# A change to a kernel

A Trainium2 kernel in raw Bass. Each change is traced through the code before it is run; then its result is given, and at the end why.

## The inputs

From the reference program:

~~~python
D_MODEL = 1024
BATCH = 1
SEQ = 512
DEPTH = 2
DEC_BATCH = 8
DEC_SEQ = 1
PAST_LEN = 1024
PAGE_SIZE = 128
ROPE_THETA = 10000.0
LN_EPS = 1e-5
NEG_INF = -1e30
ALPHA = (2 * DEPTH) ** 0.25
BETA = (8 * DEPTH) ** -0.25
N_EVEN = (DEPTH + 1) // 2
N_ODD = DEPTH // 2
WINDOW = 128
SWA_HEADS = 8
SWA_KV_HEADS = 2
SWA_HEAD_DIM = 64
SWA_GROUP = SWA_HEADS // SWA_KV_HEADS
RET_HEADS = 8
RET_DK = 64
RET_DV = 64
RET_CHUNK = 128
SWA_Q_W = SWA_HEADS * SWA_HEAD_DIM
SWA_KV_W = SWA_KV_HEADS * SWA_HEAD_DIM
RET_QK_W = RET_HEADS * RET_DK
RET_V_W = RET_HEADS * RET_DV
EVEN_SPLITS = (SWA_Q_W, SWA_KV_W, SWA_KV_W, RET_QK_W, RET_QK_W, RET_V_W, RET_V_W)
EVEN_IN_W = SWA_Q_W + 2 * SWA_KV_W + 2 * RET_QK_W + 2 * RET_V_W
EVEN_OUT_W = SWA_Q_W + RET_V_W
MLA_HEADS = 8
MLA_Q_RANK = 256
MLA_KV_RANK = 128
MLA_NOPE = 64
MLA_ROPE = 32
MLA_V = 64
MLA_IN_W = MLA_Q_RANK + MLA_KV_RANK + MLA_ROPE
MLA_ROW_W = MLA_KV_RANK + MLA_ROPE
Q_BLOCK = 128
N_MEM = 256
MEM_HEADS = 4
MOE_TOP_K = 2
~~~

The reference program's inputs, by name, type and shape:

~~~text
x_prompt: float32 [1, 512, 1024]
x_sample: float32 [8, 1, 1024]
mem_prompt: float32 [1, 256, 1024]
cache_swa_k: float32 [1, 8, 128, 2, 64]
cache_swa_v: float32 [1, 8, 128, 2, 64]
state_ret: float32 [1, 8, 8, 64, 64]
cache_mla: float32 [1, 80, 128, 160]
page_table: int32 [8, 8]
cache_mem_k: float32 [2, 8, 256, 4, 64]
cache_mem_v: float32 [2, 8, 256, 4, 64]
w_in_even: float32 [1, 1024, 2816]
swa_sink: float32 [1, 8]
ret_gn_g: float32 [1, 512]
ret_gn_b: float32 [1, 512]
w_out_even: float32 [1, 1024, 1024]
w_in_odd: float32 [1, 1024, 416]
mla_q_norm: float32 [1, 256]
mla_kv_norm: float32 [1, 128]
w_uq: float32 [1, 256, 768]
w_uk: float32 [1, 128, 8, 64]
w_uv: float32 [1, 128, 8, 64]
w_out_odd: float32 [1, 512, 1024]
w_mem_q: float32 [2, 1024, 256]
w_mem_k: float32 [2, 1024, 256]
w_mem_v: float32 [2, 1024, 256]
w_mem_o: float32 [2, 256, 1024]
moe_w_group: float32 [2, 1024, 4]
moe_b_group: float32 [2, 4]
moe_w_router: float32 [2, 1024, 16]
moe_b_router: float32 [2, 16]
moe_w_in: float32 [2, 16, 1024, 512]
moe_w_out: float32 [2, 16, 256, 1024]
ln_g: float32 [2, 3, 1024]
ln_b: float32 [2, 3, 1024]
~~~

## The kernel

This version passes the check below. Parts that the changes do not touch are left out, as marked.

~~~python
from contextlib import ExitStack
import numpy as np
import concourse.bass as bass
from concourse import mybir
F32 = mybir.dt.float32
I32 = mybir.dt.int32
U32 = mybir.dt.uint32
ALU = mybir.AluOpType
ACT = mybir.ActivationFunctionType
AX = mybir.AxisListType
P = 128
D = 1024
KD = D // P
SEQ = 512
DB = 8
T = SEQ + DB
# ... lines 17 to 27 left out
SLOTS = 5
ARENA = 20944
PIECE = 2048
EXTRA_SLOTS = 4
LATE_SLOTS = 2
ALL_SLOTS = SLOTS + EXTRA_SLOTS + LATE_SLOTS
GROUP = 32
CAP = 3 * GROUP
SPILL = 2 * T // (CAP + 1)
BLOCKS_M = NE * CAP // P
NB = BLOCKS_M + SPILL
SCATTERED = (BLOCKS_M, BLOCKS_M - 2)
PER_SPILL = ((4, 5), (9, 11))
# ... lines 41 to 47 stand in the diff
    f = np.float32
    pos = np.concatenate([np.arange(SEQ), np.full(DB, PAST)]).astype(f)
    inv64 = (f(10000.0) ** (-np.arange(0, 64, 2, dtype=f) / f(64))).astype(f)
    ang = (pos[None, :] * inv64[:, None]).astype(f)
    cos, sin = np.cos(ang).astype(f), np.sin(ang).astype(f)
    cos_f = np.tile(cos, (4, 1))
    sin_f = np.concatenate([-sin, sin, -sin, sin], 0)
    inv32 = (f(10000.0) ** (-np.arange(0, 32, 2, dtype=f) / f(32))).astype(f)
    ang2 = (pos[:, None] * inv32[None, :]).astype(f)
    c2, s2 = np.cos(ang2).astype(f), np.sin(ang2).astype(f)
    tab = np.zeros((NT * P, 64), f)
    tab[:T] = np.concatenate([c2, c2, -s2, s2], 1)
    rope_t = tab.reshape(NT, P, 64).transpose(1, 0, 2)
    q = np.arange(P)[:, None]
    s = np.arange(2 * P)[None, :]
    band = np.where((q + P - s >= 0) & (q + P - s < P), 0.0, NEG).astype(f)
    h = np.arange(8, dtype=f)
    lg = np.log1p(-np.exp2(f(-5.0) - h)).astype(f)
    by_bank = [0, 2, 4, 6, 1, 3, 5, 7]
    i = np.arange(P, dtype=f)
    diff = i[None, :] - i[:, None]
    decay = np.where(diff[:, None, :] >= 0,
                     np.exp(np.maximum(diff, 0)[:, None, :] * lg[None, :, None]), 0.0) * 0.125
    hp = (2 * np.arange(4)[None, :] + (np.arange(P) // 64)[:, None])
    qdec = np.exp((i[None, None, :] + 1) * lg[hp][:, :, None])
    kdec = np.exp((P - 1 - i)[:, None] * lg[None, :]) * 0.125
    sdec = np.exp(P * lg[hp])
# ... lines 75 to 81 stand in the diff
    token = 4 * np.arange(2)[None, :, None] + np.arange(P)[:, None, None] // 32
    small[:, OWN:OWN + 16] = np.where(token == np.arange(DB)[None, None, :], 0.0, NEG).reshape(P, 16)
    small[:8, 24:32] = vmask
    small[:, 32:36] = iota4
    small[:, 36:44] = -0.5
    small[:, IOTA:IOTA + P] = i
# ... lines 88 to 93 stand in the diff
    route[:, 0] = i[:, None] < i[None, :]
    route[:, 1] = 1.0
    before = np.arange(NE)[None, :] < np.arange(NE)[:, None]
    route[:, 2:4] = before.reshape(1, 2, P)
    return {
        "c_ident": np.eye(P, dtype=f),
        "c_cos": cos_f.astype(f), "c_sin": sin_f.astype(f),
        "c_rope": np.ascontiguousarray(rope_t, f),
        "c_band": band,
        "c_decay": np.ascontiguousarray(decay.astype(f)[:, by_bank]), "c_qdec": qdec.astype(f), "c_small": small,
        "c_route": route, "c_zeros": np.zeros((P, D), f),
# ... lines 105 to 108 left out
def sliding_steps(n):
    out = [("S", 0), ("S", 1), ("W", 0)]
    for i in range(n):
        out += [("T", i)] + ([("S", i + 2)] if i + 2 < n else []) + [("W", i + 1), ("O", i)]
    return out
def latent_steps(n):
    out = [("S", 0), ("S", 1)]
    for i in range(n):
        out += ([("S", i + 2)] if i + 2 < n else []) + [("T", i)] + ([("O", i - 1)] if i else [])
    return out + [("O", n - 1)]
SWA_WEAVE = [[("qr", 1)], [("qr", 2)], [("qr", 3)], [("kr", 0)], [("kr", 1)], [("kr", 2)], [("kr", 3)],
             [("vr", 0)], []]
SWA_SAMPLE = [("kwT",), ("vr", 1), ("swS",), ("g", 0), ("swR",), ("g", 1), ("vgs",), ("swT",), ("swO",)]
# ... lines 122 to 143 stand in the diff
    if name in ("skT", "retG", "sU", "sO", "sOt"):
        return (name, *rest)
    return (*norm_of.get(name, (name, l)), *rest)
PAGE_PE = keys("""pcT.0 pcT.1 pcT.2 pcT.3 pcT.4 pS.0 pcT.5 row.0 pcT.6 pcT.7 pS.1 row.1 pT.0 pTn.0 pT.1 pTn.1 pO.0 pO.1 pOt""")
PAGE_ACT = keys("""pcT.1 pcT.3 pcT.5 pcT.6 exp.0 exp.1 pT.0 pTn.0 pT.1 pTn.1 pO.0 pO.1""")
PAGE_DVE = keys("""pcT.0 pcT.2 pcT.4 max.0 pcT.7 scale.0 max.1 scale.1""")
# ... lines 150 to 203 left out
def decoder_step(nc, io, outs):
# ... lines 205 to 209 left out
    W = []
# ... lines 211 to 219 left out
    for i, last in enumerate(ein_last):
# ... lines 221 to 226 left out
    for l in range(DEPTH):
# ... lines 228 to 246 left out
        for e in range(NE):
            first, last = first_block(e), last_block(e)
# ... lines 249 to 260 left out
    for n, (name, src, shape, last) in enumerate(W):
# ... lines 262 to 266 left out
        before = held.setdefault(slot, [])
# ... lines 268 to 271 left out
    with ExitStack() as ctx:
        def sb(name, shape, dt=F32):
            return ctx.enter_context(nc.sbuf_tensor(name, shape, dt))
# ... lines 275 to 277 left out
        ring = sb("ring", [P, SLOTS, PIECE])
        x = sb("x", [P, NT, D])
        xT = sb("xT", [P, KD, T])
        oT = xT
        ident = sb("ident", [P, P])
        cosf = sb("cosf", [P, T])
        sinf = sb("sinf", [P, T])
        rope_t = sb("rope_t", [P, NT, 64])
# ... lines 286 to 292 stand in the diff
        slot_dest = sb("slot_dest", [P, NB], U32)
        spill = sb("spill", [1, 1 + SPILL], I32)
        lnb = sb("lnb", [P, 2, D])
        mkT = sb("mkT", [P, DEPTH, 2, 256])
        mv = sb("mv", [P, DEPTH, 2, 256])
        wr = sb("wr", [P, DEPTH, KD, 32])
        rb = sb("rb", [P, DEPTH, 20])
        ptab = sb("ptab", [1, 64], I32)
        pbuf = sb("pbuf", [P, 2, 1024])
        pT = sb("pT", [P, 2, 1024])
        rowmax = sb("rowmax", [P, 2, 4])
        negmax = sb("negmax", [P, 2, 4])
        rowsum = sb("rowsum", [P, 2, 4])
        sinke = sb("sinke", [P, 2, 4])
        sinkb = sb("sinkb", [P, 8])
        sinkr = sb("sinkr", [64, 1])
        st = sb("st", [P, 32])
# ... lines 310 to 315 left out
        at = [0]
        def part(*dims, at0=None):
            n = int(np.prod(dims))
            o = at[0] if at0 is None else at0
            if at0 is None:
                at[0] += n
                assert at[0] <= ARENA, at[0]
            v = arena[:, o:o + n]
            names = "abcde"[:len(dims)]
            if len(dims) > 1:
                v = v.rearrange("p (" + " ".join(names) + ") -> p " + " ".join(names),
                                **{c: d for c, d in zip(names, dims)})
            return v
        qaT = part(4, T)
        kaD = part(2, T)
        qrT = part(4, T)
        krT = part(4, T)
        v_tok = part(NT, 640)
        g_s = part(NT, 512)
# ... lines 335 to 343 stand in the diff
        gng = lnb[:, :, 0:512]
        mk = (part(2, 256, at0=4 * T), cosf[:, 0:512].rearrange("p (a b) -> p a b", a=2))
        Kw = part(8, P)
        Vw = part(8, P)
        early_ln = part(2, D, at0=at[0] - 16 * P)
        early_ln_end = at[0]
        ka_tok = part(P)
        ks_tok = part(512)
# ... lines 352 to 354 left out
        soT = part(4, 8)
        o_swa = (lnb[:, :, 512:1024], part(2, 512))
        o_swa_s = part(4, 8)
        qas = soT
        Ss = pT[:, :, :].rearrange("p a (b c) -> p (a b c)", b=2).rearrange("p (b j e) -> p b j e", b=8, j=4)
        mem_tok = pbuf
        memF = (part(KD, 256, at0=0), pT[:, :, :].rearrange("p a (k q) -> p (a k) q", q=256))
        at[0] = 0
# ... lines 363 to 371 left out
        at[0] = 0
# ... lines 373 to 392 left out
        ex = part(2, 256)
# ... lines 394 to 407 left out
        at[0] = 0
# ... lines 409 to 433 left out
        krp = part(16, P, at0=qn_at)
        srow = [part(1032, at0=0), part(1032, at0=qr_at - 512)]
        pTn = part(2, P, at0=1032)
        ctx_row = part(2, P, at0=1288)
        qr_rep = part(8, P, at0=768)
        pTp = pT[:, :, :].rearrange("p a (g r) -> p a g r", g=NPAGE)
# ... lines 440 to 446 stand in the diff
                 "x_out", "x_stored", "half_hidden", "q_wide_zero", "q_wide_ready", "states_out", "tokens_ready", "sq_done", "qrS_zero", "oin_ready", "qrtok_ready"]
        s = {n: sem(n) for n in names}
        pair_full = [sem(f"pair_full{i}") for i in range(4)]
# ... lines 450 to 460 left out
        def pair(key):
            return PS[:, J[key] % 4, :]
        def full(eng, key):
            n = J[key]
            eng.wait_ge(pair_full[n % 4], n // 4 + 1)
        def free(ins, key):
            ins.then_inc(pair_free[J[key] % 4], 1)
# ... lines 468 to 475 left out
        def wview(name):
# ... lines 477 to 481 left out
            elif slot < SLOTS + EXTRA_SLOTS:
                at_ = ARENA - (SLOTS + EXTRA_SLOTS - slot) * PIECE
                v = arena[:, at_:at_ + size]
            else:
                at_ = (slot - SLOTS - EXTRA_SLOTS) * PIECE
# ... lines 487 to 522 left out
        def _(sp):
# ... lines 524 to 529 left out
            def released(n):
                last = W[n][3]
                if last[0] == "moeH half":
                    sp.wait_ge(s["half_hidden"], BLOCKS_M * last[1] + last[2] + 1)
                else:
                    full(sp, last)
            def load_piece(n):
                name, src, shape, last = W[n]
# ... lines 538 to 542 left out
                elif slot >= SLOTS:
# ... lines 544 to 548 left out
                    sp.wait_ge(s["states_out"], 16 * 2 * (DB + 1))
# ... lines 550 to 576 left out
            def memory_cache(l):
# ... lines 578 to 580 left out
                else:
                    full(sp, ("sO",))
                    sp.wait_ge(s["stores_out"], 1)
                    for par in range(2):
                        for b in range(DB):
                            sp.dma_start(ret_s[0, b].rearrange("(j t) k e -> t k j e", t=2)[par],
                                         Ss[par * 64:par * 64 + 64, b, :, :]).then_inc(s["states_out"], 16)
# ... lines 588 to 591 left out
                if l == 0:
                    sp.wait_ge(s["gated_ready"], 5)
# ... lines 594 to 615 left out
        def _(pool):
# ... lines 617 to 626 left out
            def power(v):
                n_rstd[0] += 1
                pool.wait_ge(s["var_ready"], n_rstd[0])
                pool.tensor_tensor(v, v, small[0:v.shape[0], 36:36 + v.shape[1]], ALU.pow).then_inc(s["rstd_ready"], 1)
            def gains(i, t):
                if t == 0:
                    pool.wait_ge(s["ln_in"], 32 * (i + 1))
                    if i % 3 == 1:
                        pool.wait_ge(s["x_out"], 16 * NT * (i // 3 + 1))
                        pool.tensor_scalar(lnb[:, :, :], lnb[:, :, :], ALPHA, None, ALU.mult).then_inc(s["pool_step"], 1)
                        step[0] += 1
                        pool.wait_ge(s["pool_step"], step[0])
                full(pool, ("xT", i, t))
                r = ROWS[t]
                pool.tensor_tensor(x[0:r, t, :], x[0:r, t, :], lnb[0:r, 0, :], ALU.mult).then_inc(s["pool_step"], 1)
                step[0] += 1
                pool.wait_ge(s["pool_step"], step[0])
# ... lines 644 to 748 left out
            for par in range(2):
                for b in range(DB):
                    load(Ss[par * 64:par * 64 + 64, b, :, :],
                         io["state_ret"][0, b].rearrange("(j t) k e -> t k j e", t=2)[par], "state_in")
            pool.wait_ge(s["rope_done"], 14)
            pool.wait_ge(s["const_in"], 16 * 5)
            for n in range(1, 4):
                if n > 1:
                    full(pool, ("retO", n - 1))
                pool.tensor_tensor(qd, qrT[:, :, tile_cols(n)], qdec[:, :, :], ALU.mult).then_inc(s["qd_ready"], 1)
                power(st[:, 16:24])
            power(st[:, 16:24])
            pool.wait_ge(s["qd_ready"], 3)
            load(route[:, :, :], io["c_route"], "route_in")
            pool.wait_ge(s["stored"], 16 * n_stored[0])
# ... lines 764 to 772 stand in the diff
            for key in MEM_POOL:
                steps[key[0]](*key[1:])
                if key == ("vm", 3):
                    pool.wait_ge(s["stored"], 16 * n_stored[0])
                    pool.nop().then_inc(s["stores_out"], 1)
            for l in range(DEPTH):
                if l == 1:
# ... lines 780 to 784 left out
                    for b in range(SP_REQUESTS, DB):
# ... lines 786 to 803 left out
        def _(pe):
            def open_(key):
                n = J[key]
                if n >= 4:
                    pe.wait_ge(pair_free[n % 4], n // 4)
                return PS[:, n % 4, :]
            def close(mm, key):
                mm.then_inc(pair_full[J[key] % 4], 1)
# ... lines 812 to 820 left out
            def quarter(q):
                return {"tile_position": (0, 96)} if q == 3 else {}
# ... lines 823 to 855 left out
            def attention(kind, score, apply, order, between=None):
                steps = {**attention_steps(kind, score, apply), "W": between}
# ... lines 858 to 1004 left out
            steps = {"kwT": window_keys, "swS": window_scores, "swR": window_rows,
# ... lines 1006 to 1013 left out
            def ret_gated(n):
# ... lines 1015 to 1017 left out
                pe.wait_ge(s["gated_ready"], n + 1)
# ... lines 1019 to 1021 left out
            for n in range(4):
# ... lines 1023 to 1044 left out
                if n:
                    taken(pe, ("retU", n - 1))
                    pe.wait_ge(s["qd_ready"], n)
# ... lines 1048 to 1053 left out
                key = ("retU", n)
                o = open_(key)
                taken(pe, ("retK", n))
                for c in range(4):
                    mm = pe.matmul(o[:, c * P:c * P + P], kd[:, c * P:c * P + P], v_tok[:, n, 128 + c * P:256 + c * P],
# ... lines 1059 to 1061 left out
                    memory_steps[step[0]](*step[1:])
                if n:
                    ret_gated(n - 1)
            def sample_keys():
# ... lines 1066 to 1098 stand in the diff
                    return qmT[:, k, tile_cols(t)]
                if i or k >= 4:
                    return oT[:, k, tile_cols(t)]
                return o_swa[k // 2][:, k % 2, tile_cols(t)] if t < 4 else o_swa_s[:, k, :]
            def out_proj(i, t, pieces, last):
                taken(pe, last)
                key = ("y", i, t)
                o = open_(key)
                if t == NT - 1:
                    for n, name in enumerate(pieces):
                        landed(pe, name)
                        w = wview(name)
                        for k in range(2):
                            for q in range(4):
                                mm = pe.matmul(o[32 * q:32 * q + 8, 0:256], out_part(i, 2 * n + k, t), w[:, k, 256 * q:256 * q + 256],
                                               start=(n == 0 and k == 0), stop=(n == len(pieces) - 1 and k == 1), **quarter(q))
                    close(mm, key)
                    return
                for h in range(2):
                    for n, name in enumerate(pieces):
                        landed(pe, name)
                        w = wview(name)
                        for k in range(2):
                            mm = pe.matmul(o[0:ROWS[t], 512 * h:512 * h + 512], out_part(i, 2 * n + k, t),
# ... lines 1123 to 1129 stand in the diff
                    out_proj(3 * l, t, pieces, ("uv", 3) if l else ("retG", t))
                def queries(t):
                    key = ("mq", l, t)
                    o = open_(key)
                    taken(pe, ("xT", 3 * l, t))
                    landed(pe, ("mq", l))
                    w = wview(("mq", l))
# ... lines 1137 to 1156 left out
                def cache_keys(g):
                    key = ("kcT", l, g)
                    o = open_(key)
                    pe.wait_ge(s["kc_in"], 16 * DB * (l + 1))
# ... lines 1161 to 1191 left out
                def sample_outputs():
# ... lines 1193 to 1195 left out
                    pe.wait_ge(s["vc_in"], 16 * DB * (l + 1))
# ... lines 1197 to 1223 left out
                steps = {**retention_tail, "y": project, "x": lambda t: transpose_x(3 * l, t), "mq": queries,
                         **attention_steps(f"mem{l}", score, apply), "kc": cache_keys, "ms": lambda: sample_scores(0),
# ... lines 1226 to 1229 left out
            def experts(l):
# ... lines 1231 to 1305 left out
                steps = {"X": step_x, "H": step_h, "T": step_t, "Y": step_y}
# ... lines 1307 to 1367 left out
            def latent_attention():
# ... lines 1369 to 1393 left out
                steps = {"xT": transpose_x, "oin": oin, "oinT": oin_back, "ukT": latent_keys}
# ... lines 1395 to 1446 left out
                                       start=False, stop=True, **({"tile_position": (b, 0)} if b == 96 else {}))
# ... lines 1448 to 1462 left out
                wide = lambda r0: {"tile_position": (0, 96)} if r0 == 96 else {}
# ... lines 1464 to 1524 left out
                steps = {"pcT": page_latents, "pS": lambda i: open_(("pS", i)), "row": page_scores, "pT": page_probs,
# ... lines 1526 to 1561 left out
        def _(act):
            def copy(dst, src):
                return act.activation(dst, src, ACT.Copy)
            def take(key, dst, src):
                full(act, key)
                free(copy(dst, src(pair(key)) if callable(src) else src), key)
# ... lines 1568 to 1617 left out
            def take_projected(key):
# ... lines 1619 to 1625 left out
                elif key[0] == "g":
                    full(act, key)
                    g, o = gate_views(*key)
                    act.activation(g, o, ACT.Exp, scale=-1.0).then_inc(s["g_exp"], 1)
                else:
# ... lines 1631 to 1633 left out
                    for i in range(2):
                        g, o = gate_views("vgs", i)
                        act.activation(g, o, ACT.Exp, scale=-1.0).then_inc(s["g_exp"], 1)
# ... lines 1637 to 1697 left out
            def row_exps(dst, count, w, scale, sink):
# ... lines 1699 to 1702 left out
                act.activation(dst[0:count, 0:w], dst[0:count, 0:w], ACT.Exp, bias=st[0:count, 26:27], scale=scale,
                               accum_out=st[0:count, 28:29]).then_inc(s["row_exp"], 1)
# ... lines 1705 to 1708 left out
            for key in SWA_SAMPLE:
# ... lines 1710 to 1716 left out
                elif key == ("swT",):
                    row_exps(sRs, 64, P, 0.125, True)
                    take(key, pTs_sw, lambda o: o[:, 0:64])
                elif key == ("swO",):
                    take(key, o_swa_s, lambda o: o[:, 0:32].rearrange("p (c b) -> p c b", c=4))
            def take_gated(n):
                r = ROWS[n]
                take(("retG", n), oT[:, 4:8, tile_cols(n)], lambda o: o[:, 0:4 * r].rearrange("p (c q) -> p c q", c=4))
            for n in range(4):
                for at_ in ("K", "U"):
                    for key in RET_WEAVE.get((at_, n), []):
                        take_memory(key)
                if n:
# ... lines 1730 to 1738 stand in the diff
                    if l == 0 and t == 0:
                        act.wait_ge(s["states_out"], 16 * 2 * (DB + 1))
                    probs_turned(t)
                def queries(t):
                    r = ROWS[t]
                    take(("mq", l, t), qmT[:, :, tile_cols(t)], lambda o: o[:, 0:2 * r].rearrange("p (c q) -> p c q", c=2))
                def wide_queries():
                    taken(act, ("mq", l, 4))
                    act.wait_ge(s["q_wide_zero"], l + 1)
                    for h in range(4):
                        q = 64 * (h % 2)
                        ins = copy(q_wide[q:q + 64, h // 2, :, h], qmT[q:q + 64, h // 2, 512:520])
                    ins.then_inc(s["q_wide_ready"], 1)
                def row_exps():
                    key = ("msS", l)
                    n_rows[0] += 1
                    act.wait_ge(s["row_neg"], n_rows[0])
                    for i in range(2):
# ... lines 1757 to 1763 stand in the diff
                         "rex": row_exps,
                         "mT": lambda: take(("msT", l), pTm, lambda o: o[:, 0:512].rearrange("p (i c r) -> p i c r", i=2, c=2)),
                         "mO": lambda: take(("msO", l), qmT[:, :, 512:520], lambda o: o[:, 0:16].rearrange("p (c b) -> p c b", c=2)),
                         "lc": lambda t: take(("lg", l, t), logitT[:, tile_cols(t)], lambda o: o[:, 0:ROWS[t]])}
                for key in MEM_ACT[l]:
                    steps[key[0]](*key[1:])
            def experts(l):
# ... lines 1771 to 1791 left out
                def step_h(b):
# ... lines 1793 to 1796 left out
                    act.activation(ex[:, b % 2, :], pair(key)[:, 0:256], ACT.Exp, scale=-1.0).then_inc(s["moe_exp"], 1)
# ... lines 1798 to 1804 left out
                steps = {"X": step_x, "H": step_h, "T": lambda b: None, "Y": step_y}
# ... lines 1806 to 1810 left out
                with spilled(act, l):
# ... lines 1812 to 1815 left out
                    for j in range(SPILL):
# ... lines 1817 to 1819 left out
                        act.activation(ex[:, 0, :], PS[:, 1, 0:256], ACT.Exp, scale=-1.0).then_inc(sem_["act"], 1)
# ... lines 1821 to 1823 left out
                        act.activation(rows_at, PS[:, 2, :], ACT.Copy, scale=slot_gate[:, BLOCKS_M + j:BLOCKS_M + j + 1]).then_inc(sem_["act"], 1)
            def latent_attention():
# ... lines 1826 to 1849 left out
                steps = {"xT": turned, "oin": latent_squares, "oinT": back,
# ... lines 1851 to 1860 left out
                    take(("qrT", t), qrT2[:, :, tile_cols(t)], lambda o: o[:, 0:256].rearrange("p (c q) -> p c q", c=2))
# ... lines 1862 to 1885 left out
                steps = {"pcT": page_latents, "exp": page_exps,
# ... lines 1887 to 1909 left out
            for t in range(NT):
# ... lines 1911 to 1913 left out
                act.activation(rstd[0:r, t, 0:1], squares[0:r, t % 3:t % 3 + 1], ACT.Sqrt, scale=1.0 / D,
                               bias=small[0:r, EPSILON:EPSILON + 1]).then_inc(s["root_ready"], 1)
# ... lines 1916 to 1921 left out
        def _(dve):
            steps = [0]
            def link(ins):
                ins.then_inc(s["vec_step"], 1)
                steps[0] += 1
                dve.wait_ge(s["vec_step"], steps[0])
# ... lines 1928 to 1936 left out
            def gate(what, i):
                g, o = gate_views(what, i)
                dve.wait_ge(s["g_exp"], GATES.index((what, i)) + 1)
                link(dve.tensor_scalar(g, g, 1.0, None, ALU.add))
                link(dve.reciprocal(g, g))
                ins = dve.tensor_tensor(g, o, g, ALU.mult)
# ... lines 1943 to 1952 left out
            def attention_steps(kind):
# ... lines 1954 to 1975 left out
                def scale(i):
# ... lines 1977 to 1988 left out
            def sliding_attention(between):
                maxima, scale = attention_steps("swa")
# ... lines 1991 to 2001 left out
            def latent_blocks(between):
                maxima, scale = attention_steps("mla")
# ... lines 2004 to 2026 left out
            def memory_row_maxima(l):
# ... lines 2028 to 2030 left out
                dve.tensor_scalar(st[:, 26:28], st[:, 24:26], -SCALE["mem0"], None, ALU.mult).then_inc(s["row_neg"], 1)
# ... lines 2032 to 2057 left out
            def new_state(n):
# ... lines 2059 to 2067 left out
                dve.tensor_tensor(S[0:64, :, :], u[0:64, :, 0:64], S[0:64, :, :], ALU.add)
                free(dve.tensor_tensor(S[64:P, :, :], u[64:P, :, 64:P], S[64:P, :, :], ALU.add), key)
            def head_views(n):
                r = ROWS[n]
                flat = o_t[0:r, n % 2, :]
                return flat, flat.rearrange("p (h e) -> p h e", h=8), st[0:r, 8:16], st[0:r, 16:24]
            def centred(n):
                key = ("retO", n) if n < 4 else ("sOt",)
                r = ROWS[n]
                full(dve, key)
                if n >= 2:
                    full(dve, ("retG", n - 2))
                flat, heads, mean, var = head_views(n)
                by_bank = flat.rearrange("p (c q e) -> p q c e", c=4, q=2)
# ... lines 2082 to 2088 stand in the diff
                free(dve.tensor_tensor(by_bank, o, mean_b.unsqueeze(3).to_broadcast([r, 2, 4, 64]), ALU.subtract), key)
            def gated(n):
                r = ROWS[n]
                flat, heads, mean, var = head_views(n)
                sqr = o_u[0:r, :].rearrange("p (h e) -> p h e", h=8)
                wide = lambda a: a.unsqueeze(2).to_broadcast([r, 8, 64])
                taken(dve, ("retO", n) if n < 4 else ("sOt",))
# ... lines 2096 to 2101 left out
                dve.tensor_tensor(flat, flat, g_s[0:r, n, :], ALU.mult).then_inc(s["gated_ready"], 1)
# ... lines 2103 to 2114 left out
            def new_sample_state(j):
                key = ("sU", j)
                full(dve, key)
                u = pair(key).rearrange("p (b e) -> p b e", b=DB)
                for q in (0, 64):
# ... lines 2120 to 2125 stand in the diff
                o = pair(key)
                m = rms[0:r, t % 2, :]
                tab = rope_t[0:r, t, :]
                kr = rows[0:r, t, P:ROW_W]
# ... lines 2130 to 2137 left out
                free(dve.tensor_tensor(tm[:, 16:32], o[0:r, 384:400], tab[:, 48:64], ALU.mult), key)
                taken(dve, key)
                link(dve.tensor_tensor(kr, kr, tm, ALU.add))
                dve.tensor_copy(kr4[0:r, t % 2, :].rearrange("p (a b) -> p a b", a=4),
                                kr.unsqueeze(1).to_broadcast([r, 4, 32])).then_inc(s["oin_ready"], 1)
            def residual(i, t):
# ... lines 2144 to 2151 left out
                if t == NT - 1:
                    for q in range(4):
                        xq = xt[:, 256 * q:256 * q + 256]
                        ins = dve.scalar_tensor_tensor(xq, xq, ALPHA, pair(key)[32 * q:32 * q + 8, 0:256], ALU.mult, ALU.add)
# ... lines 2156 to 2166 left out
            def normalise(t, n):
                r = ROWS[t]
                dve.wait_ge(s["rstd_ready"], n)
                dve.tensor_scalar(x[0:r, t, :], x[0:r, t, :], mv_t[0:r, t, 0:1], rstd[0:r, t, 0:1], ALU.subtract, ALU.mult).then_inc(normed[t], 1)
# ... lines 2171 to 2178 left out
            def memory_stage(l):
                maxima, scale = attention_steps(f"mem{l}")
                n_of = {}
                def sample_gated(n):
                    centred(n)
                    gated(n)
                def tile_stats(i, t):
                    residual(i, t)
                    n_of[t] = stats(x[:, t, :], t)
                def gains(t):
                    xt = x[0:ROWS[t], t, :]
                    full(dve, ("xT", 3 * l, t))
                    dve.wait_ge(normed[t], 3 * l + 1)
                    dve.wait_ge(s["ln_in"], 32 * (3 * l + 1))
# ... lines 2193 to 2199 stand in the diff
                         "xm": lambda t: to_xT(3 * l + 1, t)}
                for key in MEM_DVE[l]:
                    steps[key[0]](*key[1:])
# ... lines 2203 to 2215 left out
            def combine_latents(after):
                n_of = {}
# ... lines 2218 to 2221 left out
                def finished(t):
                    r = ROWS[t]
                    dve.wait_ge(s["rstd_ready"], n_of[t])
                    dve.tensor_scalar(x[0:r, t, :], x[0:r, t, :], centre[0:r, t % 3:t % 3 + 1], rstd[0:r, t, 0:1], ALU.add, ALU.mult
                                      ).then_inc(normed[t], 1)
                steps = {"a": lambda t: first_add(2, t), "b": lambda t: second_add(2, t), "s": spread, "n": finished,
# ... lines 2228 to 2230 left out
            def combine_last():
                def rooted(t):
                    r = ROWS[t]
                    xt = x[0:r, t, :]
                    scale, mid = rstd[0:r, t, 0:1], centre[0:r, t % 3:t % 3 + 1]
# ... lines 2236 to 2240 left out
                    dve.scalar_tensor_tensor(xt, xt, scale, lnb[0:r, 1, :], ALU.mult, ALU.add).then_inc(s["last_ready"], 1)
                def summed(t):
# ... lines 2243 to 2251 left out
                    else:
                        for q in range(4):
                            xq = xt[:, 256 * q:256 * q + 256]
                            ins = dve.scalar_tensor_tensor(xq, pair(key)[32 * q:32 * q + r, 0:256], 1.0, xq, ALU.mult, ALU.add,
# ... lines 2256 to 2273 left out
            def router(l):
# ... lines 2275 to 2362 left out
                for c in range(2):
                    ins = dve.tensor_tensor(hot_block[:, NT * c:NT * c + NT, 0, :], hot4[:, c], numbers.unsqueeze(2).to_broadcast([P, NT, NB]),
# ... lines 2365 to 2386 left out
            def experts(l):
# ... lines 2388 to 2424 left out
                with spilled(dve, l):
# ... lines 2426 to 2431 left out
                    for j in range(SPILL):
                        dve.wait_ge(sem_["act"], 3 * j + 2)
                        gated_units(PS[:, 1, :], ex[:, 0, :], gate_up[:, 0, :], link_spilled).then_inc(sem_["dve"], 1)
# ... lines 2435 to 2448 left out
            def latent_attention():
                dve.memset(qlS, 0.0)
                dve.memset(qrS, 0.0).then_inc(s["qrS_zero"], 1)
                def rotate(t):
# ... lines 2453 to 2467 left out
                    else:
                        link(dve.tensor_tensor(q, q, u, ALU.add))
                        dve.tensor_copy(qr_rep[0:8, :, :].rearrange("p h (a e) -> p h a e", a=4),
                                        q.unsqueeze(2).to_broadcast([8, 8, 4, 32])).then_inc(s["qrtok_ready"], 1)
                def take(key, dst, src):
                    full(dve, key)
                    free(dve.tensor_copy(dst, src), key)
# ... lines 2475 to 2481 left out
                def gains(i):
                    if i == GAIN_BLOCKS:
                        dve.wait_ge(s["ln_in"], 32 * 3)
                    if i >= GAIN_BLOCKS:
                        t, c = divmod(i - GAIN_BLOCKS, 2)
                        xt = x[0:ROWS[t], t, :]
                        ins = dve.tensor_tensor(xt, xt, lnb[0:ROWS[t], c, :], (ALU.mult, ALU.add)[c])
# ... lines 2489 to 2495 left out
                for i in range(2):
                    own = small[:, OWN + 8 * i:OWN + 8 * i + 8]
                    ins = dve.tensor_tensor(srow[i][:, 1024:1032], pair(key)[:, 512 * i:512 * i + 8], own, ALU.add)
                free(ins, key)
                taken(dve, key)
                def page_maxima(i):
# ... lines 2502 to 2506 left out
                    dve.tensor_scalar(st[:, 26:27], st[:, 24:25], -SCALE["mla"], None, ALU.mult).then_inc(s["row_neg"], 1)
                def page_scale(i):
# ... lines 2509 to 2511 left out
                    dve.tensor_scalar(srow[i], srow[i], st[:, 30:31], None, ALU.mult).then_inc(s["row_probs"], 1)
# ... lines 2513 to 2569 left out
~~~

## The check

Each version is built for the chip and then run in the instruction-level simulator with its race detector on. The run must end, and the outputs must be finite and agree with the reference within bounds. A version can fail by a data race, a semaphore race, a deadlock, NaN or inf, wrong values, a read of memory that it has not written, or a refusal by the build. The simulator fills memory that was never written with NaN and refuses most reads of bytes that still belong to an earlier tile.

## Change 1, to the kernel above

~~~diff
--- before.py
+++ after.py
@@ -41,7 +41,7 @@
 SHARE = 4
 NOWHERE = 2048
 STEPS = (T - 1) // CAP
-LIMITS, TOKENS, FILLED, EPSILON, IOTA, OWN, SELECT = 44, 52, 57, 58, 60, 192, 208
+LIMITS, TOKENS, FILLED, EPSILON, IOTA, OWN, SELECT, HEAD_CHUNK, SAMPLE_OF = 44, 52, 57, 58, 60, 192, 208, 228, 232
 def tile_cols(t):
     return slice(t * P, t * P + ROWS[t])
 def shape_constants():
@@ -75,7 +75,7 @@
     sdec1 = np.exp(lg[hp])
     vmask = np.eye(8)
     iota4 = np.tile(np.arange(4) - 8.0, (P, 1))
-    small = np.zeros((P, 228), f)
+    small = np.zeros((P, 264), f)
     small[:, 0:8] = kdec
     small[:, 8:12] = sdec
     small[:, 12:16] = sdec1
@@ -88,6 +88,11 @@
     small[:, LIMITS:LIMITS + STEPS] = CAP * np.arange(1, STEPS + 1)
     small[:DB, FILLED] = 1.0
     small[:, EPSILON] = EPS
+    row, head = np.arange(P) // 32, np.arange(P) % 32
+    small[:, HEAD_CHUNK:HEAD_CHUNK + 4] = (head[:, None] // 2 == np.arange(4)[None, :])
+    for n in range(4):
+        own = (4 * (n // 2) + row[:, None] == np.arange(8)[None, :]) & (head[:, None] % 2 == n % 2) & (head[:, None] < 8)
+        small[:, SAMPLE_OF + 8 * n:SAMPLE_OF + 8 * n + 8] = own
     small[:, SELECT:SELECT + 20] = np.arange(P)[:, None] % 32 == np.arange(20)[None, :]
     small[:, TOKENS:TOKENS + NT] = i[:, None] + P * np.arange(NT)[None, :]
     route = np.zeros((P, 4, P), f)
@@ -122,22 +127,22 @@
 RET_WEAVE = {("K", 0): [("memF", 0, 0), ("memF", 0, 1)], ("K", 1): [("mkv", 0, 0)], ("K", 2): [("mkv", 0, 1)], ("K", 3): [("mkT", 0)]}
 def keys(text):
     return [tuple(int(w) if w.isdigit() else w for w in word.split(".")) for word in text.split()]
-MEM_PE = [keys("""y.0 skT y.1 sU.0 sU.1 sU.2 y.2 sU.3 retG.3 x.0 x.1 sO x.2 sOt y.3 retG.4 mq.0 mq.1 S.0 x.3 mq.2 S.1 T.0 S.2
+MEM_PE = [keys("""y.0 skT y.1 sU.0 sU.1 y.2 sU.2 sU.3 retG.3 x.0 x.1 sO x.2 sOt y.3 retG.4 mq.0 mq.1 S.0 x.3 mq.2 S.1 T.0 S.2
                   mq.3 O.0 T.1 S.3 T.2 y.4 kc.0 O.1 T.3 kc.1 O.2 mo.0 x.4 mo.1 mq.4 mo.2 ms kc.2 kc.3 O.3 ms2 mo.3 mT xm.0 mO
                   xm.1 mo.4 xm.2 lg.0 lg.1 xm.3 xm.4 lg.2 lg.3 lg.4 rt"""),
           keys("""y.0 y.1 x.0 y.2 x.1 y.3 x.2 y.4 mq.0 mq.1 x.3 S.0 S.1 mq.2 mq.3 T.0 S.2 O.0 T.1 mo.0 T.2 x.4 O.1 O.2 mq.4 S.3
                   mo.1 mo.2 kc.0 kc.1 T.3 O.3 ms kc.2 kc.3 ms2 mo.3 mT xm.0 xm.1 xm.2 mO mo.4 xm.3 lg.0 lg.1 lg.2 xm.4 lg.3 lg.4
                   rt""")]
-MEM_DVE = [keys("""st.0 n.0 st.1 su.0 su.1 n.1 su.2 st.2 su.3 xa.0 n.2 xa.1 ga.1 xa.2 qz g.4 ga.2 ga.0 st.3 n.3 mx.0 ga.3 sc.0
+MEM_DVE = [keys("""st.0 n.0 st.1 su.0 su.1 n.1 su.2 st.2 su.3 xa.0 n.2 xa.1 so ga.1 xa.2 qz g.4 ga.2 ga.0 st.3 n.3 mx.0 ga.3 sc.0
                    xa.3 mx.1 mx.2 sc.1 sc.2 mx.3 sc.3 st.4 n.4 xa.4 sm.0 sm.1 sm.2 nm.0 nm.2 rm ga.4 nm.1 rsc sm.3 xm.0 nm.3 xm.1
                    sm.4 xm.2 nm.4 xm.3 xm.4"""),
            keys("""qz st.0 n.0 st.1 xa.0 n.1 ga.0 st.2 xa.1 n.2 ga.1 st.3 st.4 n.3 xa.2 n.4 ga.2 xa.3 mx.0 mx.1 ga.3 sc.0 sc.1
                    mx.2 sc.2 sm.0 xa.4 ga.4 nm.0 mx.3 sm.1 sc.3 sm.2 nm.1 nm.2 rm rsc sm.3 xm.1 nm.3 xm.0 xm.2 sm.4 xm.3 nm.4 xm.4""")]
-MEM_ACT = [keys("""kst tg.3 xa.0 xa.1 so xa.2 tg.4 qm.0 qm.1 ex.0 qm.2 xa.3 tc.0 ex.1 ex.2 qm.3 oc.0 tc.1 ex.3 tc.2 kc.0 oc.1 tc.3
+MEM_ACT = [keys("""kst qs tg.3 xa.0 xa.1 xa.2 tg.4 qm.0 qm.1 ex.0 qm.2 xa.3 tc.0 ex.1 ex.2 qm.3 oc.0 tc.1 ex.3 tc.2 kc.0 oc.1 tc.3
                    kc.1 oc.2 xa.4 qm.4 qw kc.2 kc.3 oc.3 rex mT xm.0 mO xm.1 lc.0 lc.1 xm.2 xm.3 xm.4 lc.2 lc.3 lc.4"""),
            keys("""xa.0 xa.1 qm.0 xa.2 qm.1 xa.3 ex.0 ex.1 qm.2 qm.3 tc.0 oc.0 ex.2 tc.1 tc.2 xa.4 oc.1 oc.2 qm.4 qw ex.3 kc.0
                    kc.1 tc.3 kc.2 kc.3 oc.3 rex mT xm.1 xm.0 mO xm.2 lc.0 lc.1 xm.3 lc.2 xm.4 lc.3 lc.4""")]
-MEM_POOL = keys("""vm.0 vm.1 st.0 vm.2 st.1 vm.3 st.2 g.4 st.3 st.4 sm.0 sm.1 sm.2 sm.3 sm.4""")
+MEM_POOL = keys("""vm.0 vm.1 vm.2 vm.3 st.0 st.1 st.2 g.4 st.3 st.4 sm.0 sm.1 sm.2 sm.3 sm.4""")
 def memory_job(l, name, *rest):
     norm_of = {"y": ("y", 3 * l), "x": ("xT", 3 * l), "mo": ("y", 3 * l + 1), "xm": ("xT", 3 * l + 1), "kc": ("kcT", l), "ms": ("msS", l),
                "S": ("memS", l), "T": ("memT", l), "O": ("memO", l), "mT": ("msT", l), "mO": ("msO", l)}
@@ -286,7 +291,7 @@
         band = sb("band", [P, 256])
         decay = sb("decay", [P, 8, P])
         qdec = sb("qdec", [P, 4, P])
-        small = sb("small", [P, 228])
+        small = sb("small", [P, 264])
         lnc = sb("lnc", [P, 3 * DEPTH, 2, KD])
         route = qdec
         block_tokens = sb("block_tokens", [P, NB], U32)
@@ -335,9 +340,11 @@
         swap0 = at[0]
         swapb = part(2, T)
         retP = part(8, P, at0=swap0)
-        vmk = [part(8, P, at0=swap0), part(8, P, at0=at[0])]
+        vmk = part(8, P, at0=swap0)
         kd = part(512)
         qd = part(4, P)
+        q_state = qd.rearrange("p a b -> p (a b)")[:, 0:DB * GROUP].rearrange("p (b n) -> p b n", b=DB)
+        o_state = kd.rearrange("p (i c e) -> p i c e", i=2, c=4)
         S = part(4, 64)
         o_t = part(2, 512)
         o_u = part(512)
@@ -440,7 +447,7 @@
         names = ["mem_loaded", "const_in", "ident_in", "router_in", "sink_in", "gn_in", "cache_in",
                  "state_in", "newk_in", "kc_in", "vc_in", "odd_in", "ptab_in", "pages_in", "late_pages_in", "ln_in", "stored",
                  "var_ready", "rstd_ready", "x_ready", "last_ready", "swapped", "rope_done", "negmax_ready", "probs_ready",
-                 "vec_step", "pool_step", "g_exp", "qd_ready", "vm_ready", "gated_ready",
+                 "vec_step", "pool_step", "g_exp", "qd_ready", "vm_ready", "q_state_zero", "q_state_ready", "gated_ready",
                  "row_neg", "row_exp", "row_probs", "router_neg", "router_exp", "moe_exp",
                  "moe_done", "picks_ready", "places_ready", "route_in", "rope_in", "sum_ready", "squares_ready", "lnc_in", "cleared", "held_ready", "root_ready",
                  "wr_zero", "stores_out", "rows_out",
@@ -764,9 +771,14 @@
             load_ln(0, early_ln)
             memory_out(0)
             def masked_values(j):
-                full(pool, ("sU", j - 2) if j >= 2 else ("retU", 3))
-                pool.tensor_tensor(vmk[j % 2][0:8, :, :], v_tok[0:8, 4, 128 + j * P:256 + j * P].unsqueeze(1).to_broadcast([8, 8, P]),
+                if j == 0:
+                    full(pool, ("retO", 3))
+                    full(pool, ("retU", 3))
+                    pool.memset(q_state, 0.0).then_inc(s["q_state_zero"], 1)
+                    pool.wait_ge(s["q_state_zero"], 1)
+                pool.tensor_tensor(vmk[32 * j:32 * j + 8, :, :], v_tok[0:8, 4, 128 + j * P:256 + j * P].unsqueeze(1).to_broadcast([8, 8, P]),
                                    small[0:8, 24:32].unsqueeze(2).to_broadcast([8, 8, P]), ALU.mult).then_inc(s["vm_ready"], 1)
+                pool.wait_ge(s["vm_ready"], j + 1)
             def tile_power(t):
                 power(rstd[0:ROWS[t], t, 0:1])
             steps = {"vm": masked_values, "g": lambda n: power(st[0:8, 16:24]), "st": tile_power, "sm": tile_power}
@@ -1066,33 +1078,40 @@
                 key = ("skT",)
                 o = open_(key)
                 for c in range(4):
-                    mm = pe.transpose(o[0:8, c * P:c * P + P], krT[:, c, 512:520], ident[:, :])
+                    mm = pe.matmul(o[32 * c:32 * c + 8, 0:P], krT[:, c, 512:520], ident[:, :], start=True, stop=True, **quarter(c))
                 close(mm, key)
-            def state_update(j):
-                key = ("sU", j)
-                o = open_(key)
+            def state_updates(j):
+                if j % 2 == 0:
+                    return
+                pairs = [(i, open_(("sU", i))) for i in (j - 1, j)]
                 taken(pe, ("skT",))
                 pe.wait_ge(s["vm_ready"], j + 1)
                 for h in range(2):
-                    mm = pe.matmul(o[:, 512 * h:512 * h + 512], ks_tok[0:8, j * P:j * P + P],
-                                   vmk[j % 2][0:8, 4 * h:4 * h + 4, :], start=True, stop=True)
-                close(mm, key)
+                    last = []
+                    for i, o in pairs:
+                        rows_ = slice(32 * i, 32 * i + 8)
+                        last.append(pe.matmul(o[:, 512 * h:512 * h + 512], ks_tok[rows_, 0:P], vmk[rows_, 4 * h:4 * h + 4, :], start=True, stop=True,
+                                              **({"tile_position": (96, 0)} if i == 3 else {})))
+                for (i, o), mm in zip(pairs, last):
+                    close(mm, ("sU", i))
             def state_output():
                 key = ("sO",)
                 o = open_(key)
                 taken(pe, ("sU", 3))
-                for b in range(DB):
-                    for h in range(8):
-                        q, c = 64 * (h % 2), h // 2
-                        mm = pe.matmul(o[q:q + 64, c * 8 + b:c * 8 + b + 1], Ss[q:q + 64, b, c, :],
-                                       qrT[q:q + 64, c, 512 + b:513 + b], start=True, stop=True)
+                pe.wait_ge(s["q_state_ready"], 1)
+                for i in range(2):
+                    for q in range(4):
+                        mm = pe.matmul(o[32 * q:32 * q + 32, 512 * i:512 * i + 256], q_state[:, 4 * i + q, :], Ss[:, 4 * i + q, :, :],
+                                       start=True, stop=True, **quarter(q))
                 close(mm, key)
             def state_output_back():
                 key = ("sOt",)
                 o = open_(key)
                 taken(pe, ("sO",))
-                for c in range(4):
-                    mm = pe.transpose(o[0:8, c * P:c * P + P], soT[:, c, :], ident[:, :])
+                for par in range(2):
+                    for i in range(2):
+                        at_ = SAMPLE_OF + 8 * (2 * i + par)
+                        mm = pe.matmul(o[0:8, 256 * par:256 * par + 256], small[:, at_:at_ + 8], o_state[:, i, :, :], start=(i == 0), stop=(i == 1))
                 close(mm, key)
             def out_part(i, k, t):
                 if i % 3 == 1:
@@ -1123,7 +1142,7 @@
                                            w[:, k, 512 * h:512 * h + 512], start=(n == 0 and k == 0),
                                            stop=(n == len(pieces) - 1 and k == 1))
                 close(mm, key)
-            retention_tail = {"skT": sample_keys, "retG": ret_gated, "sU": state_update, "sO": state_output, "sOt": state_output_back}
+            retention_tail = {"skT": sample_keys, "retG": ret_gated, "sU": state_updates, "sO": state_output, "sOt": state_output_back}
             def memory_stage(l):
                 pieces = [("out", l, i) for i in range(2 if l else 4)]
                 def project(t):
@@ -1730,9 +1749,15 @@
                     take_gated(n - 1)
             def sample_keys():
                 full(act, ("skT",))
-                free(act.activation(ks_tok[0:8, :], pair(("skT",))[0:8, 0:512], ACT.Copy, scale=0.125), ("skT",))
-            def state_outputs():
-                take(("sO",), soT, lambda o: o[:, 0:32].rearrange("p (c b) -> p c b", c=4))
+                for c in range(4):
+                    ins = act.activation(ks_tok[32 * c:32 * c + 8, 0:P], pair(("skT",))[32 * c:32 * c + 8, 0:P], ACT.Copy, scale=0.125)
+                free(ins, ("skT",))
+            def state_queries():
+                act.wait_ge(s["q_state_zero"], 1)
+                for par in range(2):
+                    rows_ = slice(64 * par, 64 * par + 64)
+                    ins = copy(q_state[rows_, :, par:8:2], qrT[rows_, :, 512:520].rearrange("p c b -> p b c"))
+                ins.then_inc(s["q_state_ready"], 1)
             def memory_stage(l):
                 exps, probs_turned, outputs = attention_steps(f"mem{l}")
                 def turned(t):
@@ -1757,7 +1782,7 @@
                         ins = act.activation(sRm[:, i, :], pair(key)[:, 512 * i:512 * i + 256], ACT.Exp, bias=st[:, 26 + i:27 + i],
                                              scale=0.125, accum_out=st[:, 28 + i:29 + i])
                     free(ins, key)
-                steps = {"kst": sample_keys, "tg": take_gated, "so": state_outputs,
+                steps = {"kst": sample_keys, "tg": take_gated, "qs": state_queries,
                          "xa": lambda t: take_xT(3 * l, range(t, t + 1)), "xm": lambda t: take_xT(3 * l + 1, range(t, t + 1)),
                          "qm": queries, "ex": exps, "tc": turned, "oc": outputs, "qw": wide_queries,
                          "kc": lambda g: take(("kcT", l, g), KcT[:, g % 2, :, :, :], lambda o: o.rearrange("p (a b c) -> p a b c", a=2, b=2)),
@@ -2082,7 +2107,7 @@
                 if n < 4:
                     o = pair(key)[0:r, :].rearrange("p (q n) -> p q n", q=2)[:, :, 0:256].rearrange("p q (c e) -> p q c e", c=4)
                 else:
-                    o = pair(key)[0:r, 0:512].rearrange("p (c q e) -> p q c e", c=4, q=2)
+                    o = pair(key)[0:r, 0:512].rearrange("p (q c e) -> p q c e", c=4, q=2)
                 mean_b = mean.rearrange("p (c q) -> p q c", q=2)
                 link(dve.tensor_reduce(mean_b, o, AX.X, ALU.add))
                 link(dve.tensor_scalar(mean, mean, 1.0 / 64, None, ALU.mult))
@@ -2120,6 +2145,11 @@
                     ins = dve.scalar_tensor_tensor(Ss[q:q + 64, :, j, :], Ss[q:q + 64, :, j, :], small[q:q + 64, 12 + j:13 + j],
                                                    u[q:q + 64, :, q:q + 64], ALU.mult, ALU.add)
                 free(ins, key)
+            def own_chunks():
+                key = ("sO",)
+                full(dve, key)
+                free(dve.tensor_tensor(o_state, pair(key).rearrange("p (i n) -> p i n", i=2)[:, :, 0:256].rearrange("p i (c e) -> p i c e", c=4),
+                                       small[:, HEAD_CHUNK:HEAD_CHUNK + 4].unsqueeze(1).unsqueeze(3).to_broadcast([P, 2, 4, 64]), ALU.mult), key)
             def latent_rows(t):
                 key = ("oin", t)
                 r = ROWS[t]
@@ -2193,7 +2223,7 @@
                     rows_of = lnb if l else early_ln
                     link(dve.tensor_tensor(xt, xt, rows_of[0:ROWS[t], 0, :], ALU.mult))
                     link(dve.tensor_tensor(xt, xt, rows_of[0:ROWS[t], 1, :], ALU.add))
-                steps = {"su": new_sample_state, "g": sample_gated, "st": lambda t: tile_stats(3 * l, t), "n": lambda t: normalise(t, n_of[t]),
+                steps = {"su": new_sample_state, "so": own_chunks, "g": sample_gated, "st": lambda t: tile_stats(3 * l, t), "n": lambda t: normalise(t, n_of[t]),
                          "xa": lambda t: to_xT(3 * l, t), "mx": maxima, "sc": scale, "qz": lambda: wide_queries(l),
                          "rm": lambda: memory_row_maxima(l), "rsc": lambda: memory_row_scale(l),
                          "ga": gains, "sm": lambda t: tile_stats(3 * l + 1, t), "nm": lambda t: normalise(t, n_of[t]),
~~~

### Trace

1. The hunks, in order.
- Constants `HEAD_CHUNK` = 228, `SAMPLE_OF` = 232.
- Host `small` grows to 264 columns.
- Masks fill columns 228:232 and 232:264.
- `MEM_PE` moves `y.2` before `sU.2`; `so` moves from ACT to DVE; ACT gains `qs`; Pool runs `vm.0..3` back to back.
- SBUF `small` becomes [P, 264].
- `vmk` is one buffer at `swap0`; `q_state` aliases `qd`; `o_state` aliases `kd`.
- New semaphores `q_state_zero`, `q_state_ready`.
- `masked_values`: new waits, a memset, output at partitions 32j.
- PE: `skT` by matmul into quadrants, paired `sU`, new `sO` and `sOt`.
- ACT: four `ks_tok` copies, `state_queries`.
- ACT step table.
- `centred(4)` reads layout (q c e).
- DVE `own_chunks`, then the DVE step table.

2. Constants. 228 + 4 = 232 and 232 + 8·4 = 264, which fits. `SELECT` ends at 228, so nothing overlaps. The array starts as zeros and is sent whole. The load of `small` is left out.

3. Can the new orders deadlock on the four PSUM pairs? `J` is built in left-out lines; the `open_` rule `n // 4` presumes PE list order. Number y.0 = a, skT = a+1, y.1 = a+2, sU.0 = a+3, sU.1 = a+4, y.2 = a+5, sU.2 = a+6, sU.3 = a+7, retG.3 = a+8.
- At `sU.1`, PE opens a+3 (needs a−1 freed, a pre-stage job) and a+4 (needs y.0 freed, DVE `st.0`, first in its list).
- y.2 needs skT freed: ACT `kst`, first in its list.
- At `sU.3`, a+6 needs y.1 freed (`st.1`) and a+7 needs sU.0 freed (`su.0`); both depend only on earlier PE jobs.
- DVE `n.0` waits for `rstd_ready` from Pool `st.0`, now behind vm.0..3. Those wait only for retO.3, retU.3 and Pool's own semaphores, all before the stage.
- sO is a+11 and needs `su.3`; `taken(pe, ("sU", 3))` asks the same. DVE reaches `su.3` after `st.2` (y.2, already issued).
- DVE `so` sits after xa.1 and before xa.2; PE has x.1, sO, x.2, sOt. sOt (a+13) needs x.0 freed and `taken sO`; DVE runs xa.0, xa.1, so without needing sOt.
- ACT `qs` needs only Pool's memset.
Every wait is met by an earlier job; no cycle appears.

4. `q_state` = first 256 columns of `qd`. The last reader of `qd` is retO.3 on PE, closed by `full(pool, ("retO", 3))`. Pool's own last write of `qd` is covered by `pool.wait_ge(s["qd_ready"], 3)`. Memset → `q_state_zero` → ACT wait. The two ACT copies write partitions 0:64 and 64:128, columns `par:8:2`, shape [64, 8, 4], matching `qrT` rearranged to p b c. Only the second increments; ScalarE's queue is strict FIFO, and PE waits `q_state_ready` ≥ 1. All 128 × 256 elements are written before `sO`.

5. `vmk` aliases `retP` at `swap0`. `retP` is read by retO.3, now waited for directly. Each j writes partitions 32j:32j+8 (0, 32, 64, 96), disjoint, so the removed wait on sU.(j−2) guarded a reuse that no longer exists. `pool.wait_ge(s["vm_ready"], j + 1)` keeps the increments 1..4 in order, and PE waits for 2, then 4. Both inputs start at partition 0; the output starts at 32j. The Trainium skill, "GPSIMD Engine Reference", says core k works on its own 16 partitions for ordinary compute, so a shift from 0:8 to 32:40 is a doubtful operand; it states no build refusal for it. This point stays open as a possible refusal.

6. `skT`. Four matmuls, lhsT [128, 8], rhs `ident`, outputs at partitions 0, 32, 64, 96, columns 0:128 of one bank, each a complete group in its own quadrant; column tiles may share a bank, and `quarter(3)` supplies (0, 96). ACT copies exactly those partitions to `ks_tok` and frees on the last. PE waits `taken(pe, ("skT",))`. Rows read, `ks_tok[32i:32i+8, 0:P]`, are the rows written.

7. `sU` row tiles. Trip j=1: h=0 writes bank 0 of pair(sU.0) from row tile 0 and bank 0 of pair(sU.1) from row tile 32; h=1 writes bank 1 of each. Different row tiles go to different pairs, hence different banks. j=3 uses rows 64 and 96 on pairs a+6, a+7, each opened after a free. `last` is reset per h and holds the h=1 matmuls; matmuls complete in program order, so each `close` covers both banks. Increments land on distinct `pair_full` semaphores. No bank collision arises.

8. `sO` values. `Ss[64t+k, b, j, e]` is the state of head 2j+t. `q_state[p, b, n]` holds the query of head n on half n%2, chunk n//2, zero elsewhere. The product gives out[32q+n, (c e)] = Σ_k q_n[k]·state(head 2c+n%2)[k, e], wanted at c = n//2. Bank i, quadrant q hold sample 4i+q; all 128 partitions × 256 columns are written, rows n ≥ 8 as zeros. `HEAD_CHUNK` keeps c = head//2; for head ≥ 8 it is zero. `Ss` updates are covered by `taken sU.3`, DVE being in order.

9. `o_state` aliases `kd`, last read by retU.3 on PE, before sO in program order; `full(dve, ("sO",))` closes that. `kd`'s write precedes retU.3 through `taken retK`. One PSUM input only, fp32, one SBUF broadcast. The previous DVE step `xa.1` works on `xT`, not `kd`.

10. `sOt`. Mask n = 2i+par selects sample 4i+row and heads of parity par below 8. out[b, (c e)] sums partitions of sample b; only head 2c+par survives the chunk mask. Column 256·par + 64c + e is head 2c+par, which `"p (q c e) -> p q c e"` reads, agreeing with `by_bank`. Both groups share a bank × quadrant, so does the second `start` spoil the first? Order is par0 (start, stop), then par1 (start, stop). The Trainium skill, "PSUM — Partial Sum Buffer", says the start clears bits and not data; the first group is already finished, so its sum stays. PE's read of `o_state` follows `taken(pe, ("sO",))`.

11. Removed blocks. The ACT take of sO freed the pair; `own_chunks` now does it once. `soT` is no longer used here. SP's `full(sp, ("sO",))` still orders the `Ss` store after the DVE updates. ACT `turned` keeps its `states_out` wait. `stores_out` fires after vm.3, earlier than before; its `pool.wait_ge(s["stored"], ...)` remains, and SP's first wait now dominates. The former second `vmk` overlapped `kd` and `qd`; its removal frees them for the new aliases. Later arena reuse of `kd` and `qd` lies in left-out lines.

12. Space. `small` adds 36 × 4 = 144 bytes per partition, plus two semaphores; the arena does not grow. The total cannot be formed from the printed lines.

13. Weighing. The printed lines show no cycle, no unordered access and correct indexing. Possible faults remain: a refusal of the partition-shifted Pool output (step 5) or of space, then an unseen reuse of the arena. The riskiest new access is the memset and `vmk` write over `qd` and `retP`, closed by `full(pool, ("retO", 3))`. The forecast is a pass.

Verdict before the run: it passes the check (chance of passing: 66 in 100).

### Result

The version passed the check. It also gave the right result on a Trainium2 chip.

## Why change 1 passed

A near version failed with a data race:

~~~text
RaceCondition: Serialization hazard (Pool instruction with Q7 core 2 writing SBUF partitions 32-47 then Pool instruction with Q7 core 0 writing SBUF partitions 32-47): the earlier instruction is Pool instruction #90 and engine Pool is only synchronized with Pool instructions through #81 when the current instruction issues; two Q7 cores both reading, or both writing, the same 16 SBUF partitions at the same time can corrupt data and hang the Pool engine (seen on trn2 hardware). Make the Pool engine wait for the earlier instruction's completion before it issues the current one.
Earlier instruction:
[cut]
~~~

From that version to this one:

~~~diff
--- before.py
+++ after.py
@@ -776,6 +776,8 @@
                     full(pool, ("retU", 3))
                     pool.memset(q_state, 0.0).then_inc(s["q_state_zero"], 1)
+                    pool.wait_ge(s["q_state_zero"], 1)
                 pool.tensor_tensor(vmk[32 * j:32 * j + 8, :, :], v_tok[0:8, 4, 128 + j * P:256 + j * P].unsqueeze(1).to_broadcast([8, 8, P]),
                                    small[0:8, 24:32].unsqueeze(2).to_broadcast([8, 8, P]), ALU.mult).then_inc(s["vm_ready"], 1)
+                pool.wait_ge(s["vm_ready"], j + 1)
             def tile_power(t):
                 power(rstd[0:ROWS[t], t, 0:1])
~~~

The riskiest place is `masked_values`, where Pool instructions run back to back and each `tensor_tensor` reads partitions 0:8 but writes `vmk[32 * j:32 * j + 8, :, :]`.

The deciding rule comes from the message: two Q7 cores must not both read or both write the same 16 partitions at once, so Pool must wait for its earlier instruction to complete. The Trainium skill, "GPSIMD Engine Reference", says consecutive Pool instructions are no barrier between cores.

The message does not print the pair. The earlier instruction, core 2 on partitions 32-47, is likely `pool.memset(q_state, 0.0)`, which covers all 128 partitions. The later one, core 0 on 32-47, is likely j = 1, writing partitions 32:40. The bytes differ (`qd` against `swap0`), but the rule goes by partitions.

`pool.wait_ge(s["q_state_zero"], 1)` makes the memset complete before any `vmk` write. `pool.wait_ge(s["vm_ready"], j + 1)` does the same between the four writes and before `power`. The near version lacked both waits; dropping only one was not run. On trn2 this has been seen to corrupt data and hang the engine, as the message says; the near version was not run on a chip.

The trace in hindsight. The trace reached the pass without the real cause. Step 4 followed `q_state_zero` only to ACT's wait and passed over Pool's own wait; step 5 credited `pool.wait_ge(s["vm_ready"], j + 1)` with ordering the increments and took "disjoint" partitions as sufficient, missing the core-against-core hazard. Steps 3 and 7 to 10 carried the forecast and recount correctly. Step 8's "for head ≥ 8 it is zero" holds (8 // 2 = 4 matches no column). Step 5's premise that core k always works on its own fixed 16 partitions is false: the cores are counted from the operand's start partition, so core k handles partitions start+16k to start+16k+15. The result settles step 5's doubt about the partition-shifted Pool output and step 12's about space. Step 3 guessed how `J` is numbered; steps 2, 9 (the write of `kd`, what `xa.1` touches) and 11 (later arena reuse) rested on left-out lines.

To carry over. When a change puts Pool instructions back to back and their reads, or their writes, start at different partitions and share a 16-partition group, check that Pool waits for the earlier instruction's completion, even where the bytes are disjoint.
